# A change to a kernel

A Trainium2 kernel in raw Bass. Each change is traced through the code before it is run; then its result is given, and at the end why.

## The inputs

From the reference program:

~~~python
D_MODEL = 1024
BATCH = 1
SEQ = 128
DEPTH = 1
DEC_BATCH = 1
DEC_SEQ = 256
PAST_LEN = 128
GRID_W = 64
POOL_WIDTH = 512
POOL_GROUPS = 4
POOL_GROUP_DIM = POOL_WIDTH // POOL_GROUPS
POOL_WINDOWS = (2, 4, 8, 16)
MLSTM_HEADS = 4
MLSTM_HEAD_DIM = 128
MLSTM_WIDTH = MLSTM_HEADS * MLSTM_HEAD_DIM
MIX_WIDTH = POOL_WIDTH + MLSTM_WIDTH
N_DIR = 2
GATE_COLS = N_DIR * 2 * MLSTM_HEADS
IN_COLS = POOL_WIDTH + 4 * MLSTM_WIDTH + GATE_COLS
CHUNK = 64
N_EXPERTS = 64
TOP_K = 6
N_EXPERT_GROUPS = 8
TOPK_GROUPS = 4
EXPERT_DIM = 256
SHARED_DIM = 256
ROUTED_SCALE = 2.5
N_MOD = 6
EPS = 1e-6
kernel_name = "hybrid_pool_mlstm_moe_flow_step"
_drawn_inputs = setup_inputs
def setup_inputs(seed: int = 0) -> dict:
    key = jax.random.key(seed)
    ks = jax.random.split(key, 26)
    D = D_MODEL
    H, Dh = MLSTM_HEADS, MLSTM_HEAD_DIM
    def nrm(k, shape, s):
        return jax.random.normal(k, shape, jnp.float32) * s
    def gain(k):
        return 1.0 + nrm(k, (DEPTH, D), 0.05)
    b_i = nrm(ks[0], (DEPTH, N_DIR, 1, H), 0.1)
    b_f = 3.0 + 3.0 * jax.random.uniform(ks[1], (DEPTH, N_DIR, 1, H), jnp.float32)
    return {
        "x_prompt": nrm(ks[2], (BATCH, SEQ, D), 1.0),
        "x_sample": nrm(ks[3], (DEC_BATCH, DEC_SEQ, D), 1.0),
        "state_C": nrm(ks[4], (DEC_BATCH, DEPTH, N_DIR, H, Dh, Dh), 0.3),
        "state_n": nrm(ks[5], (DEC_BATCH, DEPTH, N_DIR, H, Dh), 0.3),
        "state_m": nrm(ks[6], (DEC_BATCH, DEPTH, N_DIR, H), 1.0),
        "c": nrm(ks[7], (DEC_BATCH, D), 1.0),
        "c_ctx": nrm(ks[8], (D,), 1.0),
        "w_ada": nrm(ks[9], (DEPTH, D, N_MOD * D), 0.5 * D ** -0.5),
        "b_ada": nrm(ks[10], (DEPTH, N_MOD * D), 0.1),
        "g_pre_mix": gain(ks[11]),
        "w_in": nrm(ks[12], (DEPTH, D, IN_COLS), D ** -0.5),
        "b_gate": jnp.concatenate([b_i, b_f], axis=2),
        "w_pool": nrm(ks[13], (DEPTH, POOL_GROUPS, POOL_GROUP_DIM, POOL_GROUP_DIM), POOL_GROUP_DIM ** -0.5),
        "pool_scale": 1.0 + nrm(ks[14], (DEPTH, POOL_WIDTH), 0.1),
        "w_out": nrm(ks[15], (DEPTH, MIX_WIDTH, D), MIX_WIDTH ** -0.5),
        "g_post_mix": gain(ks[16]),
        "g_pre_ffn": gain(ks[17]),
        "w_router": nrm(ks[18], (DEPTH, D, N_EXPERTS), D ** -0.5),
        "b_router": nrm(ks[19], (DEPTH, N_EXPERTS), 0.01),
        "w_expert_gu": nrm(ks[20], (DEPTH, N_EXPERTS, D, 2 * EXPERT_DIM), D ** -0.5),
        "w_expert_down": nrm(ks[21], (DEPTH, N_EXPERTS, EXPERT_DIM, D), EXPERT_DIM ** -0.5),
        "w_shared_gu": nrm(ks[22], (DEPTH, D, 2 * SHARED_DIM), D ** -0.5),
        "w_shared_down": nrm(ks[23], (DEPTH, SHARED_DIM, D), SHARED_DIM ** -0.5),
        "g_post_ffn": gain(ks[24]),
    }
def setup_inputs(seed=0):
    import zlib
    import numpy as np
    out = dict(_drawn_inputs(seed))
    spreads = {}
    factors = {'g_post_ffn': 4.048}
    for name, (base, spread) in spreads.items():
        noise = np.random.default_rng([zlib.crc32(name.encode()), seed]).standard_normal(out[name].shape)
        drawn = base * np.exp(spread * noise) if base else spread * noise
        out[name] = __import__('jax').numpy.asarray(drawn.astype(out[name].dtype))
    for name, factor in factors.items():
        out[name] = (out[name] * factor).astype(out[name].dtype)
    return out
~~~

## The kernel

This version passes the check below. Parts that the changes do not touch are left out, as marked.

~~~python
from contextlib import ExitStack
import numpy as np
import concourse.bass as bass
from concourse import mybir
P = 128
D = 1024
NC = D // P
T_CTX, T_LAT = 128, 256
T = T_CTX + T_LAT
NT = T // P
GRID_W = 64
WINDOWS = (2, 4, 8, 16)
H = 4
DH = 128
DV = DH + 1
MW = H * DH
# ... lines 17 to 32 left out
FIXED = 6
# ... lines 34 to 48 left out
    two = list(range(FIXED + TRIPLES, FIRST_SINGLE))
    one = list(range(FIRST_SINGLE, NE))
# ... lines 51 to 75 left out
LOADS = [r for g in PLAN for r, _, _ in g]
# ... lines 77 to 87 left out
C_IDENT = 0
# ... lines 89 to 124 left out
class Chain:
    def __init__(self, engine, semaphore, count=0):
        self.engine, self.semaphore, self.count = engine, semaphore, count
    def add(self, instruction):
        instruction.then_inc(self.semaphore, 1)
        self.count = self.count + 1
    def wait(self):
        self.engine.wait_ge(self.semaphore, self.count)
    def link(self, instruction):
        self.add(instruction)
        self.wait()
def build_layer(nc, t_in, t_out):
    with ExitStack() as ctx:
        cursor = [(nc.sbuf_base + 31) // 32 * 32]
        def at(name, shape, offset, dt=F32):
            return nc.alloc_sbuf_tensor_at(name, shape, dt, offset=offset)
# ... lines 141 to 150 left out
        def sem(name):
            return ctx.enter_context(nc.semaphore(name))
# ... lines 153 to 169 left out
        hT = place("hT", [P, NC, T])
        w_hi = [at(f"w_hi{k}", [P, NC // 2, MW], tail[k], F32R) for k in range(2)]
        tT_hi = [at(f"tT_hi{k}", [P, NC // 2, T], tail[2 + k], F32R) for k in range(2)]
# ... lines 173 to 178 left out
        modrow = place("modrow", [P, 12, P])
# ... lines 180 to 183 left out
        grow = place("grow", [P, 3, 2, P])
# ... lines 185 to 195 left out
        BC = region(24576)
        Z = region(49152)
# ... lines 198 to 200 left out
        ident = const[:, C_IDENT:C_IDENT + P]
# ... lines 202 to 209 left out
        g_lf = at("g_lf", [36, T], BC + 1536)
        g_t = at("g_t", [36, T], BC + 3072)
        g_b = at("g_b", [36, T], BC + 4608)
# ... lines 213 to 219 stand in the diff
        kw = [at("kw0", [P, DH], BC + 10816), at("kw1", [P, DH], BC + 11328)]
        wg_hi = at("wg_hi", [P, NC, P], BC + 12288, F32R)
        wg_lo = at("wg_lo", [P, NC, P], BC + 16384, F32R)
# ... lines 223 to 229 stand in the diff
        hgT = at("hgT", [P, NC * BATCH, P], BC)
        hgT_over = at("hgT_over", [P, NC, P], BC)
        act_s = at("act_s", [P, 2, P], BC + 16384)
# ... lines 233 to 243 left out
        kT = at("kT", [P, H, T], Z + 18432)
        v1 = at("v1", [P, NT, H, DV], Z + 24576)
        k_tok = at("k_tok", [P, MW], Z + 30784)
        poolm = at("poolm", [P, len(WINDOWS), T_CTX + 2 * T_LAT], Z + 32832)
        c0n = at("c0n", [P, 2 * H, DV], Z + 43072)
        gT = at("gT", [P, 3, NT, 2 * H], Z + 47200)
# ... lines 250 to 256 stand in the diff
                   8: at("ada_acc8", [P, 2, 512], BC + 6144), 9: at("ada_acc9", [P, 2, 512], BC + 10240)}
        h_hi = at("h_hi", [P, NT, NC, P], Z, F32R)
        h_lo = at("h_lo", [P, NT, NC, P], Z + 12288, F32R)
# ... lines 260 to 286 left out
        pool_scale = small[:, 18:22]
        ct = small[:, 22:38].rearrange("p (m c) -> p m c", m=2)
        eps = small[:, 38:39]
        sum_sq2 = small[:, 40:43]
        rstd2 = small[:, 43:46]
        psum = ctx.enter_context(nc.psum_tensor("psum", [P, 8 * 512], F32))
        def bank(b, a=0, z=512):
            return psum[:, 512 * b + a:512 * b + z]
        x_in, ct_in, const_in = sem("x_in"), sem("ct_in"), sem("const_in")
        rows_in, gate_in, pool_in = sem("rows_in"), sem("gate_in"), sem("pool_in")
        state_in, router_in, grow2_in = sem("state_in"), sem("router_in"), sem("grow2_in")
# ... lines 298 to 303 left out
        out_sem, m_out = sem("out_sem"), sem("m_out")
        dve_own, act_own = sem("dve_own"), sem("act_own")
        q_in, sel_ready, ada_part, ada_summed = sem("q_in"), sem("sel_ready"), sem("ada_part"), sem("ada_summed")
        zeroed, sc_ready, sq_ready, xn_ready = sem("zeroed"), sem("sc_ready"), sem("sq_ready"), sem("xn_ready")
        mod_ready, modT_done, modT_ready = sem("mod_ready"), sem("modT_done"), sem("modT_ready")
        mod_a_ready, h1_act, h1_dve = sem("mod_a_ready"), sem("h1_act"), sem("h1_dve")
        wgp_ready, gates_done, z_done, z_act, z_dve = (
            sem("wgp_ready"), sem("gates_done"), sem("z_done"), sem("z_act"), sem("z_dve"))
        abs_ready, soft_ready, scans_ready, w_ready, nat_ready = (
            sem("abs_ready"), sem("soft_ready"), sem("scans_ready"), sem("w_ready"), sem("nat_ready"))
        gT_done, gT_ready, em_ready, ktok_done, ktok_ready = (
            sem("gT_done"), sem("gT_ready"), sem("em_ready"), sem("ktok_done"), sem("ktok_ready"))
        w_lo_last = sem("w_lo_last")
        w_hi_ready, w_lo_ready, half_used = sem("w_hi_ready"), sem("w_lo_ready"), sem("half_used")
        th_ready, tl_ready, mhi_ready = sem("th_ready"), sem("tl_ready"), sem("mhi_ready")
# ... lines 319 to 325 stand in the diff
        yml_ready, mT_done, mT_ready, mods_out, mods_final = (
            sem("yml_ready"), sem("mT_done"), sem("mT_ready"), sem("mods_out"), sem("mods_final"))
# ... lines 328 to 353 left out
        def rows_to_dram(engine, m, first, end, semaphore):
            engine.dma_start(mod_dram[m, first:end, :].rearrange("i (j x) -> j i x", j=4), modrow[m:m + 97:32, first:end, :])\
                .then_inc(semaphore, 16)
        def row_from_dram(engine, dst, m, first, semaphore):
# ... lines 358 to 417 left out
        def low(engine, k):
            w, half = SPLIT[k]
            s = chunk[w] % PSLOTS
            cs = slice(4 * half, 4 * half + 4)
            engine.wait_ge(w_hi_ready, k + 1)
            engine.tensor_tensor(w_lo[s][:, cs, :], w_gu[s][:, cs, :], w_hi[half][:, :, :].bitcast(F32), ALU.subtract)\
                .then_inc(w_lo_ready, 1)
        LAST_HALF = SPLIT.index(("w1", 1))
        LAST_CUT = 6
        def last_low(engine, first, end, semaphore):
            s = chunk["w1"] % PSLOTS
            engine.wait_ge(w_hi_ready, LAST_HALF + 1)
            engine.tensor_tensor(w_lo[s][:, first:end, :], w_gu[s][:, first:end, :],
                                 w_hi[1][:, first - 4:end - 4, :].bitcast(F32), ALU.subtract).then_inc(semaphore, 1)
        def three(t, out, lhs, rhs, start, stop):
            t.matmul(out, lhs[0], rhs[0], start=start, stop=False)
            t.matmul(out, lhs[0], rhs[1], start=False, stop=False)
# ... lines 435 to 440 stand in the diff
            first = T_CTX - 1 if tile == 0 else T - 1 - P * (tile - 1)
            last = first - P
            return slice(first, last if last >= 0 else None, -1)
# ... lines 444 to 511 left out
        def _(sp):
            for i in range(NT):
                src = t_in["x_prompt"][0] if i == 0 else t_in["x_sample"][0, P * (i - 1):P * i, :]
                sp.dma_start(x[:, i, :], src).then_inc(x_in, 16)
            def constants_of_mixer():
                sp.dma_start(poolm[:, :, :].rearrange("p g n -> p (g n)"), t_in["pool_constants"]).then_inc(pool_in, 16)
                sp.dma_start(w_pool[:, :, :], t_in["w_pool"][0].rearrange("g c e -> c g e")).then_inc(pool_in, 16)
                sp.dma_start(c0n[:, :, 0:DH], t_in["state_C"][0, 0].rearrange("d h k v -> k (d h) v")).then_inc(state_in, 16)
                with nc.allow_non_contiguous_dma(reason="a few hundred single values"):
                    sp.dma_start(pool_scale, t_in["pool_scale"][0].rearrange("(g e) -> e g", e=P)).then_inc(pool_in, 16)
                    sp.dma_start(c0n[:, :, DH:DV].rearrange("p r o -> p (r o)"),
                                t_in["state_n"][0, 0].rearrange("d h k -> k (d h)")).then_inc(state_in, 16)
# ... lines 524 to 557 left out
            for k in range(GROUPS):
# ... lines 559 to 563 left out
                for half, h in enumerate(HALF):
                    for n, e in chosen_e.items():
# ... lines 566 to 579 left out
                        src = w_egu[e:e + 1, :, h, :] if LOADS[n] < FIXED else w_egu[bass.ds(e, 1), :, h, :]
# ... lines 581 to 639 left out
            for i in range(NT - 1):
                sp.wait_ge(y_out, i + 1)
                dst = t_out[0][0] if i == 0 else t_out[1][0, P * (i - 1):P * i, :]
                sp.dma_start(dst, x[:, i, :]).then_inc(out_sem, 16)
# ... lines 644 to 648 left out
            sp.wait_ge(m_out, 32)
        @block.scalar
        def _(a):
            own = Chain(a, act_own)
            a.wait_ge(zeroed, 1)
            for m, name in enumerate(("c_ctx", "c")):
                src = (t_in["c_ctx"] if m == 0 else t_in["c"][0]).rearrange("(p c) -> p c", c=NC)
                a.dma_start(ct[:, m, :], src).then_inc(ct_in, 16)
# ... lines 657 to 663 left out
            a.activation(sum_sq, sum_sq, ACT.Sqrt, bias=eps, scale=1.0 / D).then_inc(sq_ready, 1)
# ... lines 665 to 675 left out
            def shifted(c):
                for m, (lo, hi) in enumerate(((0, T_CTX), (T_CTX, T))):
                    a.activation(hT[:, c, lo:hi], psum[:, T * c + lo:T * c + hi], ACT.Identity,
                                 bias=modT[:, 0, c, m:m + 1], scale=modT[:, 1, c, m:m + 1]).then_inc(h1_act, 1)
            def high_tokens(first, end):
# ... lines 681 to 684 left out
                a.activation(tT_hi[first // 4][:, first % 4:end - 4 * (first // 4), :], hT[:, first:end, :], ACT.Copy)\
                    .then_inc(th_ready, 1)
# ... lines 687 to 695 left out
            def z_evac(n):
                w, i = z_units[n]
                wait_unit(a, n)
                if w == "q":
                    a.activation(qT[:, i, :], bank(z_bank(n), 0, T), ACT.Copy).then_inc(z_act, 1)
                elif w == "k":
                    a.activation(kT[:, i, :], bank(z_bank(n), 0, T), ACT.Copy, scale=DH ** -0.5).then_inc(z_act, 1)
                elif w == "u":
                    a.activation(u_tok[:, i, :], bank(z_bank(n)), ACT.Copy).then_inc(z_act, 1)
                else:
                    a.activation(o_tok[:, i, :], bank(z_bank(n)), ACT.Sigmoid).then_inc(z_act, 1)
# ... lines 707 to 710 left out
            a.wait_ge(abs_ready, 1)
            own.link(a.activation(g_t[:, :], g_t[:, :], ACT.Exp, scale=-1.0))
# ... lines 713 to 718 left out
            a.activation(g_t[:, 0:T_CTX], g_u[:, 0:T_CTX], ACT.Exp, bias=g_lf[:, T_CTX - 1:T_CTX]).then_inc(w_ready, 1)
            a.activation(g_t[:, T_CTX:T], g_lf[:, T_CTX:T], ACT.Exp, bias=m0).then_inc(w_ready, 1)
            for d in range(2):
                a.dma_start(t_out[4][0, 0, d].rearrange("(h o) -> h o", o=1),
                            g_b[32 * d:32 * d + H, T_CTX - 1:T_CTX]).then_inc(m_out, 16)
            a.wait_ge(mod_a_ready, 2)
            for m in range(2):
                a.dma_start(grow[m:m + 97:32, 0, :, :], t_in["g_post_ffn"][0].rearrange("(i j x) -> j i x", i=2, j=4))\
                    .then_inc(grow2_in, 16)
            high(6)
# ... lines 729 to 763 stand in the diff
                a.wait_ge(state_done, n + 1)
                if n >= 2:
                    a.wait_ge(unit_ready, n - 1)
                for i in range(1, NT):
                    a.activation(nd[n % 2][:, i, :], bank(7, DV * (i - 1), DV * i), ACT.Copy,
                                 scale=gT[:, 2, i, row:row + 1]).then_inc(nd_ready, 1)
                a.activation(c0n[:, row, :], bank(7, 2 * DV, 3 * DV), ACT.Copy).then_inc(c_ready, 1)
            def exponentials(n):
# ... lines 772 to 775 left out
                a.activation(kw[n % 2][:, :], k_tok[:, DH * h:DH * (h + 1)], ACT.Copy,
                             scale=gT[:, 2, 0, row:row + 1]).then_inc(kw_ready, 1)
                a.wait_ge(masked, n + 1)
                if n >= 2:
                    a.wait_ge(p_ready, n - 1)
                for b, (ks, qs) in enumerate(blocks(d)):
# ... lines 782 to 789 stand in the diff
                    exponentials(n + 2)
            own.link(a.activation(sum_sq2[:, 0:1], eps, ACT.Sqrt))
            for i in range(NT):
                a.wait_ge(mT_done, i + 1)
                a.activation(tT_hi[1][:, :, P * i:P * i + P], bank(6 + i % 2).rearrange("p (h t) -> p h t", h=H), ACT.Copy)\
                    .then_inc(mhi_ready, 1)
            def norm_mix(i):
# ... lines 797 to 801 left out
                a.activation(sum_sq[:, i:i + 1], sum_sq[:, i:i + 1], ACT.Sqrt, bias=eps, scale=1.0 / D)\
                    .then_inc(msq, 1)
            def norm_x1(i):
                a.wait_ge(x1_ready, i + 1)
                own.link(a.activation(junk[:, :], x[:, i, :], ACT.Square, accum_out=sum_sq2[:, i:i + 1]))
                a.activation(sum_sq2[:, i:i + 1], sum_sq2[:, i:i + 1], ACT.Sqrt, bias=eps, scale=1.0 / D)\
                    .then_inc(xsq, 1)
            def high_part(i):
                a.wait_ge(hp_ready, i + 1)
                a.activation(h_hi[:, i, :, :], hp[:, :].rearrange("p (q c) -> p c q", c=NC), ACT.Copy).then_inc(hi_ready, 1)
            def h2T_evac(i):
                for half in range(2):
                    a.wait_ge(h2T_done, 2 * i + half + 1)
                    a.activation(hT[:, 4 * half:4 * half + 4, P * i:P * i + P],
                                 bank(2 * i + half).rearrange("p (c t) -> p c t", c=4), ACT.Copy).then_inc(h2T_ready, 1)
# ... lines 817 to 827 left out
            a.dma_start(t_out[2][0, 0].rearrange("d h k v -> k (d h) v"), c0n[:, :, 0:DH]).then_inc(out_sem, 16)
            with nc.allow_non_contiguous_dma(reason="a few hundred single values"):
                a.dma_start(t_out[3][0, 0].rearrange("d h k -> k (d h)"),
                            c0n[:, :, DH:DV].rearrange("p r o -> p (r o)")).then_inc(out_sem, 16)
# ... lines 832 to 855 left out
            def hgT_evac(b, c):
                width = P * len(BATCHES[b])
                dst, high_first = columns_of(b, c)
                src = bank(c % 2, 0, width)
                if width == BATCH * P:
                    src = src.rearrange("p (h l q) -> p h l q" if high_first else "p (h l q) -> p l h q", h=2, l=2)
                else:
                    src = src.rearrange("p (g q) -> p g q", q=P)
                a.wait_ge(hgT_done, NC * b + c + 1)
                a.activation(dst, src, ACT.Copy).then_inc(hgT_ready, 1)
# ... lines 866 to 869 left out
            def y_high(s_last, loads, source=Y):
                a.wait_ge(dn_used[s_last], loads + dn_base(s_last))
                a.activation(y_hi[:, :], bank(source, 0, 1024), ACT.Copy).then_inc(yhi_ready, 1)
            def y_high_halves(s_last, loads, source=Y):
                a.wait_ge(first_half_done, 1)
                a.activation(y_hi[:, 0:512], bank(source), ACT.Copy).then_inc(yhi_ready, 1)
                a.wait_ge(dn_used[s_last], loads + dn_base(s_last))
                a.activation(y_hi[:, 512:1024], bank(source + 1), ACT.Copy).then_inc(yhi_ready, 1)
# ... lines 878 to 945 left out
        def _(v):
# ... lines 947 to 949 left out
            own.wait()
            v.memset(eps, EPS).then_inc(zeroed, 1)
            own.add(v.memset(modrow[:, :, :], 0.0))
            v.memset(grow[:, :, :, :], 0.0).then_inc(zeroed, 1)
# ... lines 954 to 959 left out
            own.wait()
            v.wait_ge(sq_ready, 1)
            own.link(v.reciprocal(rstd, sum_sq))
            for i in range(NT):
                v.tensor_scalar(xn[:, i, :], x[:, i, :], rstd[:, i:i + 1], None, ALU.mult).then_inc(xn_ready, 1)
            def ada_evac(i):
                if i == 0:
                    v.wait_ge(rows_in, 16 * 8)
                if i in ada_acc:
                    v.wait_ge(ada_summed, i - 3)
                    v.tensor_tensor(modrow[:, i, :], ada_out(i), modrow[:, i, :], ALU.add)                        .then_inc(mod_ready, 1)
                    return
                wait_chunk(v, f"a{max(i, 2 + i % 2)}")
                b = 6 + i % 2
                v.tensor_tensor(modrow[:, i, :], bank(b, P * (i % 4), P * (i % 4) + P), modrow[:, i, :], ALU.add)\
                    .then_inc(mod_ready, 1)
            def one_plus(i, g):
                return v.scalar_tensor_tensor(modrow[:, i:i + 2, :], modrow[:, i:i + 2, :], 1.0, grow[:, g, :, :],
                                              ALU.add, ALU.mult)
            def modulation(half):
                ada_evac(half)
                ada_evac(2 + half)
                v.wait_ge(mod_ready, 2 * half + 2)
                v.scalar_tensor_tensor(modrow[:, 2 + half, :], modrow[:, 2 + half, :], 1.0, grow[:, 0, half, :],
                                       ALU.add, ALU.mult).then_inc(mod_a_ready, 1)
# ... lines 985 to 989 left out
            def shifted(c):
                if c + 1 in ON_ACT:
                    v.wait_ge(h1_act, 2 * ON_ACT.index(c + 1) + 2)
                for m, (lo, hi) in enumerate(((0, T_CTX), (T_CTX, T))):
                    v.tensor_scalar(hT[:, c, lo:hi], psum[:, T * c + lo:T * c + hi], modT[:, 1, c, m:m + 1],
                                    modT[:, 0, c, m:m + 1], ALU.mult, ALU.add).then_inc(h1_dve, 1)
            def low_tokens(n):
                first, end = PARTS[n]
                v.wait_ge(th_ready, n + 1)
# ... lines 999 to 1007 left out
            def ada_sums(i, c_first=0, c_end=NC):
# ... lines 1009 to 1011 left out
                if c_first == 0:
# ... lines 1013 to 1017 left out
                    elif i == 5:
                        v.wait_ge(z_act, 4)
                    elif i == 6:
                        v.wait_ge(gates_done, 1)
                    elif i == 7:
                        v.wait_ge(ada_summed, 1)
                    elif i == 9:
                        v.wait_ge(ada_summed, 3)
                for c in range(c_first, c_end):
                    for m in range(2):
                        part = bank((4 if i == 4 else 6) + m)
                        out, w, k = part if c < NC - 1 else ada_acc[i][:, m, :], w_gu[s][:, c, :], scT[:, c, m:m + 1]
                        if c == 0:
                            v.tensor_scalar(out, w, k, None, ALU.mult).then_inc(ada_part, 1)
# ... lines 1032 to 1054 left out
            own.wait()
            v.scalar_tensor_tensor(g_t[:, :], g_lf[:, :], -1.0, g_lf[:, :], ALU.mult, ALU.max).then_inc(abs_ready, 1)
# ... lines 1057 to 1062 left out
            own.wait()
# ... lines 1064 to 1066 left out
            own.wait()
            own.add(v.tensor_scalar(g_lf[:, :], g_mx[:, :], -1.0, None, ALU.mult))
            own.wait()
# ... lines 1070 to 1073 left out
            for n, rows in enumerate((g_u, g_b, g_t)):
                v.tensor_copy(g_nat[0:32, n, :], rows[0:32, :]).then_inc(nat_ready, 1)
                v.tensor_copy(g_nat[32:36, n, 0:T_CTX], rows[32:36, natural(1, 0)]).then_inc(nat_ready, 1)
                v.tensor_copy(g_nat[32:36, n, T_CTX:T], rows[32:36, T - 1:T_CTX - 1:-1]).then_inc(nat_ready, 1)
            ada_sums(6, 0, 5)
            ada_evac(4)
            for n in range(8, 11):
                wait_unit(v, n)
                v.tensor_copy(v1[:, z_units[n][1], :, 0:DH], bank(z_bank(n)).rearrange("p (h e) -> p h e", h=H))\
# ... lines 1083 to 1086 left out
            ada_evac(5)
            ada_sums(7)
            ada_sums(8, 0, 6)
            ada_evac(6)
            ada_evac(7)
# ... lines 1092 to 1111 stand in the diff
                t = nd[n % 2]
                v.wait_ge(nd_ready, (NT - 1) * (n + 1))
                v.wait_ge(pv_done, n + 1)
# ... lines 1115 to 1118 left out
                raw = t[:, :, DH:DV].rearrange("p i o -> p (i o)")
                own.link(v.scalar_tensor_tensor(den, raw, -1.0, raw, ALU.mult, ALU.max))
                own.link(v.tensor_tensor(den, den, emT[:, :, row:row + 1].rearrange("p i o -> p (i o)"), ALU.max))
                own.link(v.reciprocal(rden, den))
                for i in range(NT):
                    dst = hsum[:, i, DH * h:DH * (h + 1)]
                    if d == 0:
                        ins = v.tensor_scalar(dst, t[:, i, 0:DH], rden[:, i:i + 1], None, ALU.mult)
                    else:
                        ins = v.scalar_tensor_tensor(dst, t[:, i, 0:DH], rden[:, i:i + 1], dst, ALU.mult, ALU.add)
                    if i < NT - 1:
                        own.add(ins)
# ... lines 1131 to 1137 stand in the diff
                if n >= 2:
                    v.wait_ge(e_ready, n - 1)
                v.tensor_tensor(em[d][:, :, :], bank(4 + d, 0, T).rearrange("p (i t) -> p i t", i=NT),
                                mask(d).unsqueeze(1).broadcast_to([P, NT, P]), ALU.add).then_inc(masked, 1)
            def probabilities(n):
                h, d = divmod(n, 2)
                v.wait_ge(e_ready, n + 1)
                v.wait_ge(st_done, h + 1)
                if n >= 2:
                    v.wait_ge(pv_done, n - 1)
                sa, sb = 2 * (h % 2), 2 * (h % 2) + 1
                cut = 3 if d == 0 else 2
                rest = bank(sb, P * (cut - 2), 2 * P)
                own.add(v.tensor_tensor(p_t[n % 2][:, 0:cut, :], e_t[n % 2][:, 0:cut, :],
                                        bank(sa, 0, P * cut).rearrange("p (b t) -> p b t", b=cut), ALU.mult))
# ... lines 1153 to 1161 stand in the diff
                    masked_maxima(n + 2)
            outputs(2 * H - 1)
            v.wait_ge(unit_ready, 2 * H)
            for i in range(NT):
                v.tensor_tensor(hsum[:, i, :], hsum[:, i, :], o_tok[:, i, :], ALU.mult).then_inc(yml_ready, 1)
            for i in range(NT):
                v.wait_ge(mhi_ready, i + 1)
                v.tensor_tensor(tT_lo[:, 4:8, P * i:P * i + P], bank(6 + i % 2).rearrange("p (h t) -> p h t", h=H),
                                tT_hi[1][:, :, P * i:P * i + P].bitcast(F32), ALU.subtract).then_inc(mT_ready, 1)
            def bcast(k, i):
                return bc[:, k + 3 * (i > 0), :]
            def mix_normed(i):
# ... lines 1174 to 1178 left out
                v.scalar_tensor_tensor(tn[:, :], bank(2 * i, 0, 1024), rstd[:, i:i + 1], bcast(0, i), ALU.mult, ALU.mult)\
                    .then_inc(tn_ready, 1)
            def modulated(i):
                v.wait_ge(xsq, i + 1)
                own.link(v.reciprocal(rstd2[:, i:i + 1], sum_sq2[:, i:i + 1]))
# ... lines 1184 to 1229 left out
            own.wait()
# ... lines 1231 to 1234 left out
            own.wait()
# ... lines 1236 to 1238 left out
            own.wait()
# ... lines 1240 to 1246 left out
            own.wait()
# ... lines 1248 to 1251 left out
            own.wait()
            for i in range(NT):
                own.add(v.max(best[:, i, :], ext[:, i, 0:NE]))
            own.wait()
# ... lines 1256 to 1258 left out
            own.wait()
# ... lines 1260 to 1270 left out
            v.wait_ge(mod_ready, 12)
            v.tensor_tensor(modrow[:, 10:12, :], modrow[:, 10:12, :], grow[:, 0, :, :], ALU.mult).then_inc(grow2_ready, 1)
# ... lines 1273 to 1277 left out
            own.wait()
# ... lines 1279 to 1289 left out
            def slots_of(e, weights, rows, column, first, width, after=None):
                own.add(v.tensor_copy(weights[:, :, 2 + 2 * column:4 + 2 * column],
                                      comb2[:, :, bass.ds(e, 1), :].rearrange("p i o w -> p i (o w)")))
                for i in range(NT):
                    dst = rows[:, i, first:first + width]
# ... lines 1295 to 1332 left out
            def onehot_T(par, ring):
                own.wait()
# ... lines 1335 to 1350 left out
            v.tensor_scalar(diag_s[:, :], ident[0:NE, 0:NE], items[0:NE, 1:2], None, ALU.mult).then_inc(order_item_ready, 1)
# ... lines 1352 to 1365 left out
            def over_items():
                for r in range(ROUNDS):
                    own.add(v.tensor_scalar(flags[:, r, :], part[:, :], float(CAP * r), None, ALU.is_gt))
                own.wait()
# ... lines 1370 to 1383 left out
                v.tensor_scalar(diag_r[:, :], ident[:, 0:N_OVER + 2], items[:, 1:2], None, ALU.mult).then_inc(item_ready, 1)
            def group_act(p, ring, source=GATE):
# ... lines 1386 to 1388 left out
                v.scalar_tensor_tensor(act[:, :, :].rearrange("s j q -> s q j"), sil[:, :].rearrange("s (q j) -> s q j", j=2),
                                       wsl[:, ring:ring + 1], bank(source, F, 2 * F).rearrange("s (q j) -> s q j", j=2),
                                       ALU.mult, ALU.mult).then_inc(a_ready, 1)
            def low_y(p, source=Y):
                v.wait_ge(yhi_ready, p + 1)
                v.tensor_tensor(y_lo[:, :], bank(source, 0, 1024), y_hi[:, :].bitcast(F32), ALU.subtract).then_inc(y_ready, 1)
            def low_y_halves(source):
                for n in range(2):
                    cols = slice(512 * n, 512 * (n + 1))
                    v.wait_ge(yhi_ready, GROUPS + n)
                    v.tensor_tensor(y_lo[:, cols], bank(source + n), y_hi[:, cols].bitcast(F32), ALU.subtract).then_inc(y_ready, 1)
            def f_add(p):
                for c in range(6):
# ... lines 1402 to 1404 left out
                    dst = f_acc[:, i, 512 * n:512 * (n + 1)]
                    v.tensor_tensor(dst, dst, bank(5 + n), ALU.add).then_inc(f_added, 1)
            def over_table():
# ... lines 1408 to 1410 left out
                own.wait()
# ... lines 1412 to 1449 left out
            def f_add_closing(p):
                if p in ADDED:
# ... lines 1452 to 1454 left out
                    dst = f_acc[:, NT - 1, 512:1024]
                    v.tensor_tensor(dst, dst, bank(GATE_CLOSING), ALU.add).then_inc(f_added, 1)
# ... lines 1457 to 1473 left out
            def gated(i, source):
                v.wait_ge(total_done, i + 1)
                v.tensor_tensor(last_t[i][:, :], bank(source, 0, 1024),
                                gate_rows[min(i, 1)][:, :], ALU.mult).then_inc(gated_ready, 1)
            def result(i):
# ... lines 1479 to 1481 left out
                for cols in [slice(0, D)] if i < NT - 1 else [slice(0, 512), slice(512, D)]:
                    v.scalar_tensor_tensor(x[:, i, cols], last_t[i][:, cols], rstd[:, i:i + 1], x[:, i, cols],
                                           ALU.mult, ALU.add).then_inc(y_out, 1)
# ... lines 1485 to 1520 left out
        def _(g):
            g.wait_ge(zeroed, 2)
            ada_rows = t_in["b_ada"][0].rearrange("(i j x) -> j i x", i=12, j=4)
            for m in range(2):
                g.dma_start(modrow[m:m + 97:32, :, :], ada_rows).then_inc(rows_in, 16)
                for n, name in enumerate(("g_pre_mix", "g_post_mix", "g_pre_ffn")):
                    g.dma_start(grow[m:m + 97:32, n, :, :], t_in[name][0].rearrange("(i j x) -> j i x", i=2, j=4))\
                        .then_inc(rows_in, 16)
            low(g, 0)
            g.wait_ge(gu_in[3], 16)
            g.dma_start(wgs[:, :, :], w_in[:, :, 5 * MW:5 * MW + 16]).then_inc(gate_in, 16)
            with nc.allow_non_contiguous_dma(reason="a few single gate and state values"):
                for d in range(2):
                    g.dma_start(b_gate[32 * d:32 * d + H, :], t_in["b_gate"][0, d].rearrange("g h -> h g"))\
# ... lines 1535 to 1546 stand in the diff
                    row_from_dram(g, bc[:, 3 * m + k, :], m, first, bc_in[m])
            low(g, 12)
            last_low(g, 4, LAST_CUT, w_lo_ready)
            g.wait_ge(mods_final, 2)
# ... lines 1551 to 1559 left out
            for m in range(2):
                rows_to_dram(g, m, 10, 12, gate_out)
        @block.tensor
        def _(t):
            def ada(i):
# ... lines 1565 to 1570 left out
                if i >= 4:
                    t.wait_ge(mod_ready, max(i - 1, 4))
                    t.wait_ge(z_act, min(i - 1, 4))
# ... lines 1574 to 1576 left out
                                       scT[:, c, :], w_gu[s][:, c, P * j:P * j + P],
                                       start=(c == 0), stop=(c == NC - 1), tile_position=(0, 32 * j))
                ins.then_inc(gu_used[s], 1)
# ... lines 1580 to 1586 stand in the diff
                for m in range(2):
                    for j in range(4):
                        ins = t.matmul(ada_out(i)[32 * j:32 * j + 32, :],
                                       sel[:, m, :], ada_acc[i][:, m, P * j:P * j + P],
                                       start=(m == 0), stop=(m == 1), tile_position=(0, 32 * j))
                ins.then_inc(ada_summed, 1)
            ada(0)
            t.wait_ge(const_in, 16)
            for i in range(NT):
                t.wait_ge(xn_ready, i + 1)
                for c in range(NC):
                    ins = t.transpose(psum[:, T * c + P * i:T * c + P * i + P], xn[:, i, P * c:P * c + P], ident)
            ada(2)
            def modulation_T(half):
# ... lines 1601 to 1603 left out
                for i in (half, 2 + half):
                    ins = t.matmul(bank(6, P + 8 * i, P + 8 * i + 8), modrow[:, i, :],
                                   ident.rearrange("p (j r) -> p j r", j=4)[:, :, 0:2], start=True, stop=True)
# ... lines 1607 to 1609 left out
            def z_chunk(w):
                units = [n for n, (name, _) in enumerate(z_units) if name == w]
                s = chunk[w] % PSLOTS
                for half in range(2):
                    t.wait_ge(w_lo_ready, SPLIT.index((w, half)) + 1)
                    if w == "q":
                        t.wait_ge(tl_ready, 2 * half + 1)
                    for n in units:
# ... lines 1618 to 1623 left out
                        if half == 0 and prior is not None:
                            if prior in by_act:
                                t.wait_ge(z_act, by_act.index(prior) + 1)
                            else:
                                t.wait_ge(z_dve, by_dve.index(prior) + 1)
                        for j in range(4):
# ... lines 1630 to 1632 left out
                            if w in "qk":
                                cols = slice(DH * i, DH * (i + 1))
                                ins = three(t, bank(z_bank(n), 0, T), (w_hi[half][:, j, cols], w_lo[s][:, c, cols]),
                                            (tT_hi[half][:, j, :], tT_lo[:, c, :]), c == 0, c == NC - 1)
                            else:
                                cols = slice(P * i, P * (i + 1))
                                ins = three(t, bank(z_bank(n)), (tT_hi[half][:, j, cols], tT_lo[:, c, cols]),
                                            (w_hi[half][:, j, :], w_lo[s][:, c, :]), c == 0, c == NC - 1)
                        if half:
# ... lines 1642 to 1647 stand in the diff
                z_chunk(w)
                if w == "q":
                    t.wait_ge(wgp_ready, 4)
                    for c in range(NC):
                        ins = three(t, bank(6, 0, T), (wg_hi[:, c, :], wg_lo[:, c, :]),
                                    (tT_hi[c // 4][:, c % 4, :], tT_lo[:, c, :]), c == 0, c == NC - 1)
                    ins.then_inc(gates_done, 1)
                if w == "k":
                    ada_total(4)
# ... lines 1657 to 1662 stand in the diff
                    t.wait_ge(mod_ready, 5)
                    t.wait_ge(w_ready, 2)
                    t.wait_ge(nat_ready, 9)
                    for a_ in range(3):
                        for tile in range(NT):
                            col = T + 24 * a_ + 8 * tile
                            ins = t.matmul(bank(1, col, col + 2 * H), g_nat[:, a_, P * tile:P * tile + P],
                                           ident[0:36, 0:64].rearrange("p (d r) -> p d r", d=2)[:, :, 0:H],
# ... lines 1671 to 1683 stand in the diff
                cols = slice(P * g, P * g + P)
                b = bank(2 + g % 2, 0, T)
                t.matmul(b[:, 0:T_CTX], u_tok[:, 0, cols], poolm[:, g, 0:T_CTX], start=True, stop=True)
                for k in range(2):
# ... lines 1688 to 1707 stand in the diff
                sa, sb = 2 * (h % 2), 2 * (h % 2) + 1
                t.matmul(bank(sa, 0, P), kT[:, h, 0:P], qT[:, h, 0:P], start=True, stop=True)
                t.matmul(bank(sa, P, 3 * P), kT[:, h, P:2 * P], qT[:, h, P:T], start=True, stop=True)
                t.matmul(bank(sb, 0, 2 * P), kT[:, h, 2 * P:T], qT[:, h, P:T], start=True, stop=True)\
                    .then_inc(st_done, 1)
            def minus_maxima(n):
                h, d = divmod(n, 2)
                if n >= 2:
                    t.wait_ge(e_ready, n - 1)
                q = slice(32 * d, 32 * d + H)
# ... lines 1718 to 1728 stand in the diff
                products(t, n)
                if n % 2 and n // 2 + 2 < H:
                    scores(n // 2 + 2)
            def wo_step(n, half, i):
                s = chunk[f"w{n}"] % PSLOTS
                for j in range(4):
                    c = 4 * half + j
                    cols = slice(P * i, P * (i + 1))
                    ins = three(t, bank(2 * i + n), (tT_hi[half][:, j, cols], tT_lo[:, c, cols]),
# ... lines 1738 to 1744 left out
            t.wait_ge(w_lo_ready, SPLIT.index(("w0", 0)) + 1)
# ... lines 1746 to 1763 left out
            t.wait_ge(w_lo_ready, SPLIT.index(("w0", 1)) + 1)
# ... lines 1765 to 1767 left out
            t.wait_ge(w_lo_ready, SPLIT.index(("w1", 0)) + 1)
            wo_step(1, 0, 0)
            wo_step(1, 0, 1)
            t.wait_ge(w_lo_ready, LAST_HALF + 1)
# ... lines 1772 to 1827 left out
            t.wait_ge(mod_ready, 12)
# ... lines 1829 to 2122 left out
def kernel(**inputs):
# ... lines 2124 to 2131 left out
    for key, a in arrays.items():
        t_in[key[3:]] = nc.dram_tensor(key, a.shape, mybir.dt.from_np(a.dtype), kind="ExternalInput").ap()
    t_out = [nc.dram_tensor(f"out_{i}", shape, F32, kind="ExternalOutput").ap() for i, shape in enumerate(_OUTS)]
# ... lines 2135 to 2137 left out
~~~

## The check

Each version is built for the chip and then run in the instruction-level simulator with its race detector on. The run must end, and the outputs must be finite and agree with the reference within bounds. A version can fail by a data race, a semaphore race, a deadlock, NaN or inf, wrong values, a read of memory that it has not written, or a refusal by the build. The simulator fills memory that was never written with NaN and refuses most reads of bytes that still belong to an earlier tile.

## Change 1, to the kernel above

~~~diff
--- before.py
+++ after.py
@@ -213,7 +213,7 @@
         g_u = at("g_u", [36, T], BC + 6144)
         g_mx = at("g_mx", [36, T], BC + 7680)
         em = [at("em0", [P, NT, P], BC), at("em1", [P, NT, P], BC + 9280)]
-        ident_r = at("ident_r", [36, 36], BC + 1536, F32R)
+        ident_r = at("ident_r", [36, 36], BC + 23552, F32R)
         mx_hi = at("mx_hi", [36, T], BC + 3072, F32R)
         mx_lo = at("mx_lo", [36, T], BC + 4608, F32R)
         nd = [at("nd0", [P, NT, DV], BC + 6144), at("nd1", [P, NT, DV], BC + 7712)]
@@ -223,7 +223,7 @@
         wgs = at("wgs", [P, NC, 16], BC + 20480)
         e_t = [at("e0", [P, 4, P], BC + 15104), at("e1", [P, 4, P], BC + 17152)]
         p_t = [at("p0", [P, 4, P], BC + 19200), at("p1", [P, 4, P], BC + 21248)]
-        dT = [at("dT0", [P, T], BC + 15104), at("dT1", [P, T], BC + 17152)]
+        dT = [at("dT0", [P, T], BC + 6144), at("dT1", [P, T], BC + 7712)]
         w_pool = at("w_pool", [P, len(WINDOWS), P], BC + 21248)
         g_nat = at("g_nat", [36, 3, T], BC + 15104)
         bc = at("bc", [P, 6, D], BC)
@@ -250,7 +250,7 @@
         emT = at("emT", [P, NT, 2 * H], Z + 47488)
         modT = at("modT", [P, 2, NC, 2], Z + 47584)
         def ada_out(i):
-            return bank(5 if i in (5, 7) else 1, 0, P)
+            return bank(5 if i in (5, 7) else 6 if i == 9 else 1, 0, P)
         sel = at("sel", [P, 2, 32], BC + 23296)
         ada_acc = {4: at("ada_acc4", [P, 2, 512], Z), 5: at("ada_acc5", [P, 2, 512], Z + 4096),
                    6: at("ada_acc6", [P, 2, 512], BC + 10240), 7: at("ada_acc7", [P, 2, 512], Z),
@@ -319,7 +319,7 @@
         dT_done, dT_ready, yp_done, yp_ready = sem("dT_done"), sem("dT_ready"), sem("yp_done"), sem("yp_ready")
         st_done, nm_done, masked, e_ready, p_ready = (
             sem("st_done"), sem("nm_done"), sem("masked"), sem("e_ready"), sem("p_ready"))
-        mx_ready = sem("mx_ready")
+        mx_ready, mxlo_ready, mxhi_ready, yp_first = sem("mx_ready"), sem("mxlo_ready"), sem("mxhi_ready"), sem("yp_first")
         pv_read, state_done = sem("pv_read"), sem("state_done")
         pv_done, nd_ready, unit_ready, kw_ready, c_ready = (
             sem("pv_done"), sem("nd_ready"), sem("unit_ready"), sem("kw_ready"), sem("c_ready"))
@@ -435,6 +435,9 @@
             return t.matmul(out, lhs[1], rhs[0], start=False, stop=stop)
         SH_BANK = [0, 2, 4]
         STEPS = 9
+        MAXIMA = ((slice(0, 32), slice(0, T), slice(0, T)),
+                  (slice(32, 36), slice(0, T_CTX), slice(T_CTX - 1, None, -1)),
+                  (slice(32, 36), slice(T_CTX, T), slice(T - 1, T_CTX - 1, -1)))
         def natural(d, tile):
             if d == 0:
                 return slice(P * tile, P * tile + P)
@@ -729,35 +732,23 @@
             high(7)
             a.wait_ge(gT_ready, 1)
             a.activation(emT[:, :, :], gT[:, 1, :, :], ACT.Exp, scale=-1.0).then_inc(em_ready, 1)
+            for rows, dst, src in MAXIMA:
+                a.activation(mx_hi[rows, dst], g_lf[rows, src], ACT.Copy).then_inc(mxhi_ready, 1)
             high(8)
             for n in range(11, 14):
                 z_evac(n)
+            own.link(a.activation(sum_sq2[:, 0:1], eps, ACT.Exp))
             high(9)
+            a.wait_ge(ktok_done, 1)
+            a.activation(k_tok[:, :], bank(0), ACT.Copy).then_inc(ktok_ready, 1)
             high(10)
             a.wait_ge(ada_summed, 4)
             for n in range(14, 17):
                 z_evac(n)
             high(11)
-            a.wait_ge(ktok_done, 1)
-            a.activation(k_tok[:, :], bank(0), ACT.Copy).then_inc(ktok_ready, 1)
-            a.wait_ge(pool_in, 48)
-            def pool_out(g):
-                a.wait_ge(yp_done, g + 1)
-                a.activation(hT[:, g, :], bank(4 + g % 2, 0, T), ACT.Copy, scale=pool_scale[:, g:g + 1])\
-                    .then_inc(yp_ready, 1)
-            for g in range(4):
-                a.wait_ge(dT_done, g + 1)
-                if g >= 2:
-                    a.wait_ge(yp_done, g - 1)
-                a.activation(dT[g % 2][:, :], bank(2 + g % 2, 0, T), ACT.Copy).then_inc(dT_ready, 1)
-                if g >= 1:
-                    pool_out(g - 1)
-            pool_out(3)
-            a.wait_ge(mods_final, 2)
-            for m in range(2):
-                rows_to_dram(a, m, 4, 10, mods_out)
-            a.wait_ge(yp_ready, 4)
-            a.activation(tT_hi[0][:, :, :], hT[:, 0:4, :], ACT.Copy).then_inc(th_ready, 1)
+            def high_pool():
+                a.wait_ge(yp_ready, 3)
+                a.activation(tT_hi[0][:, :, :], hT[:, 0:4, :], ACT.Copy).then_inc(th_ready, 1)
             def numerators(n):
                 h, d = divmod(n, 2)
                 row = H * d + h
@@ -782,8 +773,13 @@
                     src = em[d][:, qs, :] if ks == qs else bank(4 + d, P * qs, P * qs + P)
                     ins = a.activation(e_t[n % 2][:, b, :], src, ACT.Exp, bias=gT[:, 0, ks, row:row + 1])
                 ins.then_inc(e_ready, 1)
+            a.wait_ge(ada_summed, 6)
+            a.wait_ge(pool_in, 48)
             exponentials(0)
+            a.wait_ge(yp_done, 1)
+            a.activation(hT[:, 0, :], bank(6, 0, T), ACT.Copy, scale=pool_scale[:, 0:1]).then_inc(yp_first, 1)
             exponentials(1)
+            high_pool()
             for n in range(2 * H):
                 numerators(n)
                 if n + 2 < 2 * H:
@@ -1092,20 +1088,20 @@
             ada_sums(8, 6)
             ada_sums(9)
             ada_evac(8)
-            v.wait_ge(m_out, 32)
-            for rows, dst in ((slice(0, 32), slice(0, T)), (slice(32, 36), slice(0, T_CTX)), (slice(32, 36), slice(T_CTX, T))):
-                if rows.start == 0:
-                    src = g_lf[rows, :]
-                else:
-                    src = g_lf[rows, natural(1, 0)] if dst.start == 0 else g_lf[rows, T - 1:T_CTX - 1:-1]
-                own.link(v.tensor_copy(mx_hi[rows, dst], src))
-                own.add(v.tensor_tensor(mx_lo[rows, dst], src, mx_hi[rows, dst].bitcast(F32), ALU.subtract))
-            own.wait()
             v.tensor_copy(ident_r[:, :], const[0:36, C_IDENT:C_IDENT + 36]).then_inc(mx_ready, 1)
-            ada_evac(9)
-            v.wait_ge(mod_ready, 10)
-            v.tensor_tensor(modrow[:, 4:6, :], modrow[:, 4:6, :], grow[:, 1, :, :], ALU.mult).then_inc(mods_final, 1)
-            one_plus(8, 2).then_inc(mods_final, 1)
+            def difference(g):
+                v.wait_ge(dT_done, g + 1)
+                if g >= 2:
+                    v.wait_ge(yp_done, g - 1)
+                v.tensor_copy(dT[g % 2][:, :], bank(2 + g % 2, 0, T)).then_inc(dT_ready, 1)
+            def pool_out(g):
+                v.wait_ge(yp_done, g + 1)
+                v.tensor_scalar(hT[:, g, :], bank(6 + g % 2, 0, T), pool_scale[:, g:g + 1], None, ALU.mult)\
+                    .then_inc(yp_ready, 1)
+            def modulations():
+                v.wait_ge(mod_ready, 10)
+                v.tensor_tensor(modrow[:, 4:6, :], modrow[:, 4:6, :], grow[:, 1, :, :], ALU.mult).then_inc(mods_final, 1)
+                one_plus(8, 2).then_inc(mods_final, 1)
             def outputs(n):
                 h, d = divmod(n, 2)
                 row = H * d + h
@@ -1131,7 +1127,7 @@
                 ins.then_inc(unit_ready, 1)
                 own.wait()
             v.wait_ge(em_ready, 1)
-            v.wait_ge(yp_ready, 4)
+            v.wait_ge(pool_in, 48)
             def masked_maxima(n):
                 d = n % 2
                 v.wait_ge(nm_done, n + 1)
@@ -1153,9 +1149,21 @@
                 v.tensor_tensor(p_t[n % 2][:, cut:4, :], e_t[n % 2][:, cut:4, :],
                                 rest.rearrange("p (b t) -> p b t", b=4 - cut), ALU.mult).then_inc(p_ready, 1)
             masked_maxima(0)
+            difference(0)
             masked_maxima(1)
+            difference(1)
+            ada_evac(9)
+            difference(2)
+            probabilities(0)
+            pool_out(1)
+            difference(3)
+            pool_out(2)
+            pool_out(3)
             for n in range(2 * H):
-                probabilities(n)
+                if n:
+                    probabilities(n)
+                if n == 1:
+                    modulations()
                 if n >= 1:
                     outputs(n - 1)
                 if n + 2 < 2 * H:
@@ -1535,12 +1543,23 @@
                         .then_inc(gate_in, 16)
                     g.dma_start(m0[32 * d:32 * d + H, :], t_in["state_m"][0, 0, d].rearrange("(h o) -> h o", o=1))\
                         .then_inc(gate_in, 16)
-            for k in range(1, 12):
+            for k in range(1, 8):
+                low(g, k)
+            g.wait_ge(m_out, 32)
+            g.wait_ge(mxhi_ready, 3)
+            g.wait_ge(w_lo_ready, 8)
+            for n, (rows, dst, src) in enumerate(MAXIMA):
+                g.tensor_tensor(mx_lo[rows, dst], g_lf[rows, src], mx_hi[rows, dst].bitcast(F32), ALU.subtract)\
+                    .then_inc(mxlo_ready, 1)
+                g.wait_ge(mxlo_ready, n + 1)
+            for k in range(8, 12):
                 low(g, k)
             g.wait_ge(th_ready, len(PARTS) + 1)
             g.tensor_tensor(tT_lo[:, 0:4, :], hT[:, 0:4, :], tT_hi[0][:, :, :].bitcast(F32), ALU.subtract).then_inc(tl_ready, 1)
+            g.wait_ge(mods_final, 2)
+            for m in range(2):
+                rows_to_dram(g, m, 4, 10, mods_out)
             g.wait_ge(mods_out, 32)
-            g.wait_ge(m_out, 32)
             g.wait_ge(unit_ready, 2 * H)
             for m in range(2):
                 for k, first in enumerate((4, 8, 6)):
@@ -1580,7 +1599,7 @@
             def ada_total(i):
                 wait_chunk(t, f"a{i}")
                 t.wait_ge(sel_ready, 2)
-                t.wait_ge(mod_ready, i if i in (4, 9) else i - 1)
+                t.wait_ge(mod_ready, i if i == 4 else min(i - 1, 7))
                 t.wait_ge(z_act, 8)
                 if i >= 6:
                     t.wait_ge(gT_ready, 1)
@@ -1642,6 +1661,12 @@
                             ins.then_inc(gu_used[s] if n in ends else z_done, 1)
                     if half == 0:
                         ins.then_inc(half_used, 1)
+            def keys_T():
+                t.wait_ge(z_act, 8)
+                t.wait_ge(abs_ready, 1)
+                for h in range(H):
+                    ins = t.transpose(bank(0, DH * h, DH * (h + 1)), kT[:, h, 0:P], ident)
+                ins.then_inc(ktok_done, 1)
             for w in "qkvou":
                 if w == "k":
                     wait_chunk(t, "a4")
@@ -1657,6 +1682,7 @@
                 if w == "o":
                     ada_total(6)
                     ada_total(7)
+                    keys_T()
                 if w == "u":
                     ada_total(8)
                 if w == "v":
@@ -1671,13 +1697,9 @@
                                            start=True, stop=True)
                     ins.then_inc(gT_done, 1)
                     ada_total(5)
-            t.wait_ge(z_act, 8)
-            t.wait_ge(abs_ready, 1)
-            for h in range(H):
-                ins = t.transpose(bank(0, DH * h, DH * (h + 1)), kT[:, h, 0:P], ident)
-            ins.then_inc(ktok_done, 1)
             t.wait_ge(pool_in, 48)
             t.wait_ge(z_act, 14)
+            t.wait_ge(mod_ready, 8)
             def differences(g):
                 if g >= 2:
                     t.wait_ge(dT_ready, g - 1)
@@ -1688,20 +1710,15 @@
                     ins = t.matmul(b[:, T_CTX:T], u_tok[:, 1 + k, cols],
                                    poolm[:, g, T_CTX + T_LAT * k:T_CTX + T_LAT * (k + 1)], start=(k == 0), stop=(k == 1))
                 ins.then_inc(dT_done, 1)
-            differences(0)
-            for g in range(4):
-                if g < 3:
-                    differences(g + 1)
-                if g == 1:
-                    ada_total(9)
+            def pooled(g):
                 t.wait_ge(dT_ready, g + 1)
-                if g >= 2:
-                    t.wait_ge(yp_ready, g - 1)
-                t.matmul(bank(4 + g % 2, 0, T), w_pool[:, g, :], dT[g % 2][:, :], start=True, stop=True).then_inc(yp_done, 1)
-            t.wait_ge(state_in, 32)
-            t.wait_ge(yp_ready, 4)
-            t.wait_ge(ktok_ready, 1)
-            t.wait_ge(mod_ready, 10)
+                if g == 0:
+                    t.wait_ge(mod_ready, 10)
+                if g == 2:
+                    t.wait_ge(yp_first, 1)
+                if g == 3:
+                    t.wait_ge(yp_ready, 1)
+                t.matmul(bank(6 + g % 2, 0, T), w_pool[:, g, :], dT[g % 2][:, :], start=True, stop=True).then_inc(yp_done, 1)
             def scores(h):
                 if h >= 2:
                     t.wait_ge(p_ready, 2 * (h - 1))
@@ -1718,11 +1735,25 @@
                 row = ident_r[q, 32 * d + h:32 * d + h + 1].broadcast_to([H, P])
                 t.matmul(bank(4 + d, 0, T), row, mx_hi[q, :], start=True, stop=False)
                 t.matmul(bank(4 + d, 0, T), row, mx_lo[q, :], start=False, stop=True).then_inc(nm_done, 1)
+            ada_total(9)
             t.wait_ge(mx_ready, 1)
+            t.wait_ge(mxlo_ready, 3)
             minus_maxima(0)
+            differences(0)
             minus_maxima(1)
+            differences(1)
+            pooled(0)
+            differences(2)
+            t.wait_ge(ktok_ready, 1)
             scores(0)
+            pooled(1)
+            differences(3)
+            pooled(2)
+            pooled(3)
+            t.wait_ge(dT_ready, 4)
             scores(1)
+            t.wait_ge(yp_ready, 3)
+            t.wait_ge(state_in, 32)
             for n in range(2 * H):
                 if n + 2 < 2 * H:
                     minus_maxima(n + 2)
~~~

### Trace

1. The hunks, in order.
 - `ident_r` moves to BC+23552; `dT` moves to BC+6144 and BC+7712.
 - `ada_out(9)` becomes bank 6.
 - Semaphores `mxlo_ready`, `mxhi_ready` and `yp_first` are new, with the table `MAXIMA`.
 - ACT writes `mx_hi`, preloads Exp through `sum_sq2`, evacuates `k_tok` earlier, and loses the dT copies, three of the four `pool_out` and `rows_to_dram`.
 - ACT gains waits `ada_summed` 6 and `pool_in` 48, the evacuation of group 0, and `high_pool`.
 - DVE loses the maxima split and gains `difference`, `pool_out` 1 to 3 and `modulations`.
 - Pool gains `mx_lo` and `rows_to_dram`.
 - PE changes `ada_total`'s wait, moves `keys_T`, moves the pool products to banks 6 and 7, and reorders the head.

2. Space of `ident_r`. It holds 36*4 = 144 bytes, BC+23552 to 23696, within the 24576-byte region. `sel` is 2*32*4 = 256 bytes from 23296 and ends at exactly 23552. `p1` and `w_pool` end at 23296. `bc` covers the whole region but is loaded after `g.wait_ge(unit_ready, 2 * H)`, past every read of `ident_r`. Clear of the printed tiles.

3. Space of `dT`. dT0 is 6144..7680, dT1 7712..9248. Older tiles there are `g_u`, `g_mx` and `ada_acc8` (6144..10240). DVE's `ada_evac(8)` waits `ada_summed` 5, so PE has finished reading `ada_acc8` before `difference(0)`. `v.wait_ge(em_ready, 1)` follows ACT's reads of `g_u`. The later tiles `nd0` and `nd1` are first written by ACT after `state_done` 1. PE issues product 0 after all `pooled` calls and after `yp_ready` 3, so dT is dead by then.

4. Is `em1` (9280..10816) written while `ada_acc9` (10240..14336) is still needed? `masked_maxima(1)` stands before `ada_evac(9)` on DVE. It waits `nm_done` 2; PE issues `ada_total(9)` before `minus_maxima(0)`. The Trainium skill's TensorE page says matmuls start and complete in program order, so `nm_done` 2 means `ada_acc9` has been read. `kw0` at 10816 also lies in `ada_acc9`; ACT's `a.wait_ge(ada_summed, 6)` (totals 4 to 9 make six) covers it.

5. `mx_hi` over `g_t`. ACT writes it after `gT_ready` 1, which follows `gT_done`, which follows `t.wait_ge(nat_ready, 9)`: the copies out of `g_t` are finished. The source `g_lf` was final before ACT used it for `w_ready`. The three MAXIMA entries cover rows 0:32 and both parts of rows 32:36; the reversed slices equal those removed. Partition starts 0 and 32 match on both sides.

6. `mx_lo` over `g_b`. Pool waits `m_out` 32, so the DMAs out of `g_b` have landed, and `mxhi_ready` 3, which carries the nat copies. All operands are SBUF, legal for Pool. PE waits `mx_ready` 1 (now `ident_r` alone) and `mxlo_ready` 3; the latter cannot occur before `mxhi_ready` 3, so `mx_hi` is covered.

7. Can Pool's new place in its queue lock? `low(g, 7)` needs `w_hi_ready` 8, from `high(7)`, which ACT issues before `mx_hi`. `w_lo_ready` 8 is met by k = 0..7 on Pool itself. `z_chunk("u")` needs `low(8)`, after `mx_lo`, whose inputs need only ACT work ahead of `high(8)`. ACT's `ktok_done` wait needs `keys_T`, which PE reaches after the "o" chunk and totals 6 and 7, before "u". Those totals wait on DVE evacuations and sums, which show no need of ACT's later work. No cycle in printed lines.

8. Bank 0 and `keys_T`. PE now writes bank 0 before the "u" chunk. If `z_bank(14..16)` used bank 0 this would collide; `z_bank` is left out. `scores(0)`, the next printed user, waits `ktok_ready`.

9. Bank 6 and `ada_total(9)`. The wait falls from `mod_ready` 9 to min(8,7) = 7. Was 9 guarding the sums? Total 7 waited only `mod_ready` 6, evac 5, which DVE issues before `ada_sums(7)`; so sum readiness cannot come from `mod_ready` and must come from `wait_chunk`, whose body is left out. The 9 matched bank 1's previous output, evac 8, and bank 6 no longer needs it. DVE's partial sums of 9 in banks 6 and 7 are read into `ada_acc9` before that sum is complete. `pooled(0)` then waits `mod_ready` 10, after evac 9 reads bank 6.

10. Pool loop by hand. PE: mm0 (bank 4), diff0 (bank 2), mm1 (bank 5), diff1 (bank 3), pooled0 [dT_ready 1, mod_ready 10], diff2 [dT_ready 1], scores0, pooled1 [dT_ready 2], diff3 [2], pooled2 [3, yp_first], pooled3 [4, yp_ready 1], scores1, then `yp_ready` 3. DVE: mask0, difference0, mask1, difference1, evac9, difference2 [dT_done 3, yp_done 1], probabilities0, pool_out1 [yp_done 2], difference3 [dT_done 4, yp_done 2], pool_out2, pool_out3. ACT: exp0 [masked 1], evac 0 [yp_done 1], exp1 [masked 2], high_pool [yp_ready 3]. Each wait is fed by something earlier on the other queue; `probabilities(0)` needs `e_ready` 1 and `st_done` 1, both issued before pooled1. It terminates.

11. Reuse in that loop. Bank 6 is rewritten by pooled2 after `yp_first`; bank 7 by pooled3 after `pool_out(1)`. dT0 is rewritten after `yp_done` 1, dT1 after `yp_done` 2. Banks 2 and 3 go to scores1 after `dT_ready` 4. Bank 5 held `ada_out(7)`; `mod_ready` 8 stands before mm1. Bank 1 held `ada_out(8)`; pooled0's `mod_ready` 10 precedes scores0. `w_pool` and `p1` share 21248..23296: `probabilities(1)` writes it after `pool_out(3)`, hence after `yp_done` 4.

12. Does `high_pool` read `hT[:, 0]` from its own engine without waiting? It waits `yp_ready` 3; the second and third come from pool_out2 and pool_out3, which need pooled2, which waited `yp_first` 1. The write is therefore complete. Pool's `tT_lo` follows through `th_ready`. The increments of `yp_ready` number exactly three, all on DVE.

13. Removed waits. `yp_ready` 4 on DVE is replaced by `pool_in` 48, which `pool_scale` needs. `modulations()` waits `mod_ready` 10; Pool's `rows_to_dram` waits `mods_final` 2 and then `mods_out` 32. PE still waits `state_in` 32 before products. The Exp into `sum_sq2` reads `eps`, set early, and is overwritten later.

14. Weighing. The riskiest new access is `em1` and `kw0` over `ada_acc9`, closed by PE order before `nm_done` and by `ada_summed` 6. What remains open are left-out lines (`z_bank`, other tiles at BC). The printed lines show no fault, so a pass is the forecast.

Verdict before the run: it passes the check (chance of passing: 82 in 100).

### Result

The version passed the check. It also gave the right result on a Trainium2 chip.

## Why change 1 passed

A near version failed with a data race:

~~~text
RaceCondition: Serialization hazard (Pool instruction with Q7 core 2 reading SBUF partitions 32-47 then Pool instruction with Q7 core 0 reading SBUF partitions 32-47): the earlier instruction is Pool instruction #26 and engine Pool is only synchronized with Pool instructions through #24 when the current instruction issues; two Q7 cores both reading, or both writing, the same 16 SBUF partitions at the same time can corrupt data and hang the Pool engine (seen on trn2 hardware). Make the Pool engine wait for the earlier instruction's completion before it issues the current one.
Earlier instruction:
[cut]
~~~

From that version to this one:

~~~diff
--- before.py
+++ after.py
@@ -320,5 +320,5 @@
         st_done, nm_done, masked, e_ready, p_ready = (
             sem("st_done"), sem("nm_done"), sem("masked"), sem("e_ready"), sem("p_ready"))
-        mx_ready, mxhi_ready, yp_first = sem("mx_ready"), sem("mxhi_ready"), sem("yp_first")
+        mx_ready, mxlo_ready, mxhi_ready, yp_first = sem("mx_ready"), sem("mxlo_ready"), sem("mxhi_ready"), sem("yp_first")
         pv_read, state_done = sem("pv_read"), sem("state_done")
         pv_done, nd_ready, unit_ready, kw_ready, c_ready = (
@@ -1548,7 +1548,9 @@
             g.wait_ge(m_out, 32)
             g.wait_ge(mxhi_ready, 3)
-            for rows, dst, src in MAXIMA:
+            g.wait_ge(w_lo_ready, 8)
+            for n, (rows, dst, src) in enumerate(MAXIMA):
                 g.tensor_tensor(mx_lo[rows, dst], g_lf[rows, src], mx_hi[rows, dst].bitcast(F32), ALU.subtract)\
-                    .then_inc(mx_ready, 1)
+                    .then_inc(mxlo_ready, 1)
+                g.wait_ge(mxlo_ready, n + 1)
             for k in range(8, 12):
                 low(g, k)
@@ -1735,5 +1737,6 @@
                 t.matmul(bank(4 + d, 0, T), row, mx_lo[q, :], start=False, stop=True).then_inc(nm_done, 1)
             ada_total(9)
-            t.wait_ge(mx_ready, 4)
+            t.wait_ge(mx_ready, 1)
+            t.wait_ge(mxlo_ready, 3)
             minus_maxima(0)
             differences(0)
~~~

The easiest place to break is the Pool queue around `MAXIMA`. `low(g, 7)` shows no partition slice, so it starts at partition 0 and its core 2 reads 32-47. The second and third entries use `slice(32, 36)`; cores are counted from the operand's start partition, so their core 0 reads from partition 32. `low(g, 8)` then returns those partitions to core 2.

The message gives the rule: two Q7 cores reading the same 16 partitions at once can corrupt data and hang Pool, unless Pool waits for the earlier instruction. The Trainium skill's GPSIMD page says consecutive Pool instructions are no barrier between cores, but its example is a stale read, not two reads.

The near version had no completion wait between these instructions. Its message, core 2 then core 0 on 32-47, likely names `low(g, 7)` and the second entry: the first, `slice(0, 32)`, starts at 0 and fills only cores 0 and 1. Here `g.wait_ge(w_lo_ready, 8)` holds until the eight `low` calls 0 to 7 finish. `g.wait_ge(mxlo_ready, n + 1)` follows each entry, so the third is complete before `low(g, 8)`. The starting kernel made this split on DVE, off Pool.

The removal of only one of these waits was not run.

The trace in hindsight. The forecast was right. One detail of step 1 is false: ACT does not gain the wait on `pool_in` 48, which the starting kernel already had on ACT and the change only moves; nothing in the verdict hangs on it. The verdict rests on steps 4, 10 and 11: PE order before `nm_done`, the hand-run pool loop, and the bank reuse. The trace missed the hazard that the near version met: step 6 checked only data readiness and "All operands are SBUF, legal for Pool", and step 7 counted `w_lo_ready` 8 as a possible lock without giving its purpose. Steps 8 and 9 rested on left-out lines, `z_bank` and `wait_chunk`; the pass shows no fault there in the simulated run, and the chip gave the right result.

To carry over. When work moves onto Pool with operands that start at another partition than its neighbours', recount which Q7 core serves each 16 partitions from each start, and look for a completion wait both before and after the moved instructions.
